# RMS normalisation moved to a broadcast-matmul helper: `spread`, its constants, its call sites and the small-tile pool size

A Trainium2 kernel in Tile, reviewed for correctness before it was run.

## The reference

~~~python
import math
import jax, jax.numpy as jnp
from jax import lax
import numpy as np
D_MODEL = 1024
BATCH = 1
SEQ = 1024
DEPTH = 2
ROPE_THETA = 10000.0
QBLOCK = 128
NORM_EPS = 1e-6
NEG_INF = -1e30
MLA_HEADS = 8
MLA_Q_LORA = 384
MLA_KV_LORA = 256
MLA_NOPE = 64
MLA_ROPE = 32
MLA_V = 64
SWA_HEADS = 8
SWA_KV_HEADS = 2
SWA_HD = 64
SWA_WINDOW = 128
DIFF_HEADS = 4
DIFF_HD = 64
FOX_HEADS = 8
FOX_HD = 64
FORGET_BIAS_MEAN = 3.0
EVEN_WIDTH = MLA_HEADS * MLA_V + SWA_HEADS * SWA_HD
ODD_WIDTH = DIFF_HEADS * 2 * DIFF_HD + FOX_HEADS * FOX_HD
EVEN_SPLITS = [MLA_Q_LORA, MLA_KV_LORA, MLA_ROPE, SWA_HEADS * SWA_HD,
               SWA_KV_HEADS * SWA_HD, SWA_KV_HEADS * SWA_HD, EVEN_WIDTH]
ODD_SPLITS = [DIFF_HEADS * 2 * DIFF_HD, DIFF_HEADS * 2 * DIFF_HD, DIFF_HEADS * 2 * DIFF_HD,
              FOX_HEADS * FOX_HD, FOX_HEADS * FOX_HD, FOX_HEADS * FOX_HD, FOX_HEADS, ODD_WIDTH]
EVEN_IN = sum(EVEN_SPLITS)
ODD_IN = sum(ODD_SPLITS)
kernel_name = 'hybrid_mla_swa_diff_fox_block'
def rmsnorm(x, g):
    xf = x.astype(jnp.float32)
    y = xf * lax.rsqrt(jnp.mean(xf * xf, axis=-1, keepdims=True) + NORM_EPS)
    return (y * g.astype(jnp.float32)).astype(x.dtype)
def split_cols(z, sizes):
    offs = [int(o) for o in np.cumsum(sizes)[:-1]]
    return jnp.split(z, offs, axis=-1)
def rope_tables(seq, dim):
    inv = 1.0 / (ROPE_THETA ** (jnp.arange(0, dim, 2, dtype=jnp.float32) / dim))
    ang = jnp.arange(seq, dtype=jnp.float32)[:, None] * inv[None, :]
    return jnp.cos(ang), jnp.sin(ang)
def apply_rope(x, cos, sin):
    half = x.shape[-1] // 2
    x1, x2 = x[..., :half], x[..., half:]
    c = cos[None, :, None, :].astype(x.dtype)
    s = sin[None, :, None, :].astype(x.dtype)
    return jnp.concatenate([x1 * c - x2 * s, x2 * c + x1 * s], axis=-1)
def causal_block_mask(blk, seq):
    t = blk * QBLOCK + jnp.arange(QBLOCK)
    return jnp.arange(seq)[None, :] <= t[:, None]
def sweep_query_blocks(block_fn, q_arrays):
    b, s = q_arrays[0].shape[0], q_arrays[0].shape[1]
    nblk = s // QBLOCK
    def to_blocks(a):
        return jnp.moveaxis(a.reshape(b, nblk, QBLOCK, *a.shape[2:]), 1, 0)
    xs = (jnp.arange(nblk), tuple(to_blocks(a) for a in q_arrays))
    out = lax.map(lambda args: block_fn(args[0], *args[1]), xs)
    out = jnp.moveaxis(out, 0, 1)
    return out.reshape(b, s, *out.shape[3:])
def mla_attention(q_nope, q_rope, k_nope, k_rope, v):
    seq = k_nope.shape[1]
    scale = (MLA_NOPE + MLA_ROPE) ** -0.5
    def block(blk, qn, qr):
        s = jnp.einsum('bqhd,bkhd->bhqk', qn, k_nope) + jnp.einsum('bqhr,bkr->bhqk', qr, k_rope)
        s = jnp.where(causal_block_mask(blk, seq), s.astype(jnp.float32) * scale, NEG_INF)
        p = jax.nn.softmax(s, axis=-1).astype(v.dtype)
        return jnp.einsum('bhqk,bkhd->bqhd', p, v)
    return sweep_query_blocks(block, (q_nope, q_rope))
def swa_sink_attention(q, k, v, sinks):
    b, s, h, d = q.shape
    kvh = k.shape[2]
    g = h // kvh
    w = SWA_WINDOW
    n = s // w
    qb = q.reshape(b, n, w, kvh, g, d)
    def band(a):
        ap = jnp.pad(a, ((0, 0), (w, 0), (0, 0), (0, 0))).reshape(b, n + 1, w, kvh, d)
        return jnp.concatenate([ap[:, :-1], ap[:, 1:]], axis=2)
    kb, vb = band(k), band(v)
    sc = jnp.einsum('bnqkgd,bnjkd->bnkgqj', qb, kb).astype(jnp.float32) * (d ** -0.5)
    qpos = (jnp.arange(n) * w)[:, None, None] + jnp.arange(w)[None, :, None]
    kpos = (jnp.arange(n) * w - w)[:, None, None] + jnp.arange(2 * w)[None, None, :]
    mask = (kpos <= qpos) & (qpos - kpos < w) & (kpos >= 0)
    sc = jnp.where(mask[None, :, None, None], sc, NEG_INF)
    sink = jnp.broadcast_to(sinks.astype(jnp.float32).reshape(1, 1, kvh, g, 1, 1), sc.shape[:-1] + (1,))
    p = jax.nn.softmax(jnp.concatenate([sc, sink], axis=-1), axis=-1)[..., :-1].astype(v.dtype)
    o = jnp.einsum('bnkgqj,bnjkd->bnqkgd', p, vb)
    return o.reshape(b, s, h, d)
def diff_attention(q1, q2, k1, k2, v, lam):
    seq = k1.shape[1]
    scale = DIFF_HD ** -0.5
    def block(blk, a, c):
        mask = causal_block_mask(blk, seq)
        s1 = jnp.where(mask, jnp.einsum('bqhd,bkhd->bhqk', a, k1).astype(jnp.float32) * scale, NEG_INF)
        s2 = jnp.where(mask, jnp.einsum('bqhd,bkhd->bhqk', c, k2).astype(jnp.float32) * scale, NEG_INF)
        p = (jax.nn.softmax(s1, axis=-1) - lam * jax.nn.softmax(s2, axis=-1)).astype(v.dtype)
        return jnp.einsum('bhqk,bkhe->bqhe', p, v)
    return sweep_query_blocks(block, (q1, q2))
def forgetting_attention(q, k, v, fcum):
    seq = k.shape[1]
    scale = FOX_HD ** -0.5
    f_key = jnp.transpose(fcum, (0, 2, 1))
    def block(blk, qb, fq):
        s = jnp.einsum('bqhd,bkhd->bhqk', qb, k).astype(jnp.float32) * scale
        s = s + jnp.transpose(fq, (0, 2, 1))[..., None] - f_key[:, :, None, :]
        s = jnp.where(causal_block_mask(blk, seq), s, NEG_INF)
        p = jax.nn.softmax(s, axis=-1).astype(v.dtype)
        return jnp.einsum('bhqk,bkhd->bqhd', p, v)
    return sweep_query_blocks(block, (q, fcum))
def even_mixer(h, w_in, q_norm, kv_norm, w_uq, w_ukv, sinks, w_out, rope_lat, rope_head):
    b, s, _ = h.shape
    z = h @ w_in
    z_cq, z_ckv, z_kr, z_sq, z_sk, z_sv, z_gate = split_cols(z, EVEN_SPLITS)
    cos_r, sin_r = rope_lat
    cos_h, sin_h = rope_head
    q = (rmsnorm(z_cq, q_norm) @ w_uq).reshape(b, s, MLA_HEADS, MLA_NOPE + MLA_ROPE)
    q_nope = q[..., :MLA_NOPE]
    q_rope = apply_rope(q[..., MLA_NOPE:], cos_r, sin_r)
    kv = (rmsnorm(z_ckv, kv_norm) @ w_ukv).reshape(b, s, MLA_HEADS, MLA_NOPE + MLA_V)
    k_nope = kv[..., :MLA_NOPE]
    v_mla = kv[..., MLA_NOPE:]
    k_rope = apply_rope(z_kr[:, :, None, :], cos_r, sin_r)[:, :, 0, :]
    o_mla = mla_attention(q_nope, q_rope, k_nope, k_rope, v_mla).reshape(b, s, MLA_HEADS * MLA_V)
    q_s = apply_rope(z_sq.reshape(b, s, SWA_HEADS, SWA_HD), cos_h, sin_h)
    k_s = apply_rope(z_sk.reshape(b, s, SWA_KV_HEADS, SWA_HD), cos_h, sin_h)
    v_s = z_sv.reshape(b, s, SWA_KV_HEADS, SWA_HD)
    o_swa = swa_sink_attention(q_s, k_s, v_s, sinks).reshape(b, s, SWA_HEADS * SWA_HD)
    o = jnp.concatenate([o_mla, o_swa], axis=-1) * jax.nn.silu(z_gate)
    return o @ w_out
def odd_mixer(h, w_in, forget_bias, lam_p, subln, w_out, rope_head, layer):
    b, s, _ = h.shape
    z = h @ w_in
    z_dq, z_dk, z_dv, z_fq, z_fk, z_fv, z_ff, z_gate = split_cols(z, ODD_SPLITS)
    cos_h, sin_h = rope_head
    q = apply_rope(z_dq.reshape(b, s, 2 * DIFF_HEADS, DIFF_HD), cos_h, sin_h).reshape(b, s, DIFF_HEADS, 2, DIFF_HD)
    k = apply_rope(z_dk.reshape(b, s, 2 * DIFF_HEADS, DIFF_HD), cos_h, sin_h).reshape(b, s, DIFF_HEADS, 2, DIFF_HD)
    v_d = z_dv.reshape(b, s, DIFF_HEADS, 2 * DIFF_HD)
    lam_init = 0.8 - 0.6 * math.exp(-0.3 * layer)
    lp = lam_p.astype(jnp.float32)
    lam = jnp.exp(jnp.sum(lp[0] * lp[1])) - jnp.exp(jnp.sum(lp[2] * lp[3])) + lam_init
    o_d = diff_attention(q[:, :, :, 0], q[:, :, :, 1], k[:, :, :, 0], k[:, :, :, 1], v_d, lam)
    o_d = (rmsnorm(o_d, subln) * (1.0 - lam_init)).reshape(b, s, DIFF_HEADS * 2 * DIFF_HD)
    fq = z_fq.reshape(b, s, FOX_HEADS, FOX_HD)
    fk = z_fk.reshape(b, s, FOX_HEADS, FOX_HD)
    fv = z_fv.reshape(b, s, FOX_HEADS, FOX_HD)
    logf = jax.nn.log_sigmoid(z_ff.astype(jnp.float32) + forget_bias.astype(jnp.float32))
    fcum = jnp.cumsum(logf, axis=1)
    o_f = forgetting_attention(fq, fk, fv, fcum).reshape(b, s, FOX_HEADS * FOX_HD)
    o = jnp.concatenate([o_d, o_f], axis=-1) * jax.nn.silu(z_gate)
    return o @ w_out
def setup_inputs(seed: int = 0) -> dict:
    key = jax.random.key(seed)
    ks = jax.random.split(key, 20)
    n_even = (DEPTH + 1) // 2
    n_odd = DEPTH // 2
    def nrm(k, shape, std):
        return std * jax.random.normal(k, shape, jnp.float32)
    return {
        'x': nrm(ks[0], (BATCH, SEQ, D_MODEL), 1.0),
        'c': nrm(ks[1], (BATCH, D_MODEL), 1.0),
        'w_ada': nrm(ks[2], (DEPTH, D_MODEL, 3 * D_MODEL), 0.5 * D_MODEL ** -0.5),
        'b_ada': nrm(ks[3], (DEPTH, 3 * D_MODEL), 0.01),
        'g_pre': 1.0 + nrm(ks[4], (DEPTH, D_MODEL), 0.02),
        'g_post': 1.0 + nrm(ks[5], (DEPTH, D_MODEL), 0.02),
        'ev_w_in': nrm(ks[6], (n_even, D_MODEL, EVEN_IN), D_MODEL ** -0.5),
        'ev_q_norm': 1.0 + nrm(ks[7], (n_even, MLA_Q_LORA), 0.02),
        'ev_kv_norm': 1.0 + nrm(ks[8], (n_even, MLA_KV_LORA), 0.02),
        'ev_w_uq': nrm(ks[9], (n_even, MLA_Q_LORA, MLA_HEADS * (MLA_NOPE + MLA_ROPE)), MLA_Q_LORA ** -0.5),
        'ev_w_ukv': nrm(ks[10], (n_even, MLA_KV_LORA, MLA_HEADS * (MLA_NOPE + MLA_V)), MLA_KV_LORA ** -0.5),
        'ev_sinks': nrm(ks[11], (n_even, SWA_HEADS), 0.5),
        'ev_w_out': nrm(ks[12], (n_even, EVEN_WIDTH, D_MODEL), EVEN_WIDTH ** -0.5),
        'od_w_in': nrm(ks[13], (n_odd, D_MODEL, ODD_IN), D_MODEL ** -0.5),
        'od_forget_bias': FORGET_BIAS_MEAN + nrm(ks[14], (n_odd, FOX_HEADS), 0.5),
        'od_lambda': nrm(ks[15], (n_odd, 4, DIFF_HD), 0.1),
        'od_subln': 1.0 + nrm(ks[16], (n_odd, 2 * DIFF_HD), 0.02),
        'od_w_out': nrm(ks[17], (n_odd, ODD_WIDTH, D_MODEL), ODD_WIDTH ** -0.5),
    }
def reference(x, c, w_ada, b_ada, g_pre, g_post, ev_w_in, ev_q_norm, ev_kv_norm, ev_w_uq, ev_w_ukv,
              ev_sinks, ev_w_out, od_w_in, od_forget_bias, od_lambda, od_subln, od_w_out):
    seq = x.shape[1]
    rope_head = rope_tables(seq, SWA_HD)
    rope_lat = rope_tables(seq, MLA_ROPE)
    cond = jax.nn.silu(c)
    for layer in range(DEPTH):
        mod = cond @ w_ada[layer] + b_ada[layer]
        shift, scale, gate = jnp.split(mod, 3, axis=-1)
        h = rmsnorm(x, g_pre[layer]) * (1.0 + scale[:, None, :]) + shift[:, None, :]
        i = layer // 2
        if layer % 2 == 0:
            y = even_mixer(h, ev_w_in[i], ev_q_norm[i], ev_kv_norm[i], ev_w_uq[i], ev_w_ukv[i],
                           ev_sinks[i], ev_w_out[i], rope_lat, rope_head)
        else:
            y = odd_mixer(h, od_w_in[i], od_forget_bias[i], od_lambda[i], od_subln[i], od_w_out[i],
                          rope_head, layer)
        x = x + gate[:, None, :] * rmsnorm(y, g_post[layer])
    return x
_drawn_inputs = setup_inputs
def setup_inputs(seed=0):
    import zlib
    import numpy as np
    out = dict(_drawn_inputs(seed))
    spreads = {}
    factors = {'b_ada': 3.006,
     'g_pre': 5.278,
     'g_post': 6.526,
     'ev_q_norm': 8.0,
     'ev_kv_norm': 8.0,
     'ev_sinks': 8.0,
     'od_subln': 8.0}
    for name, (base, spread) in spreads.items():
        noise = np.random.default_rng([zlib.crc32(name.encode()), seed]).standard_normal(out[name].shape)
        drawn = base * np.exp(spread * noise) if base else spread * noise
        out[name] = __import__('jax').numpy.asarray(drawn.astype(out[name].dtype))
    for name, factor in factors.items():
        out[name] = (out[name] * factor).astype(out[name].dtype)
    return out
~~~

## The kernel before

This version passed the check below.

Parts that the change does not touch are left out, as marked.

~~~python
import math
from contextlib import ExitStack
import numpy as np
import concourse.bass as bass
import concourse.tile as tile
from concourse import mybir
from concourse._compat import with_exitstack
F32 = mybir.dt.float32
F32R = mybir.dt.float32r
I32 = mybir.dt.int32
BF16 = mybir.dt.bfloat16
AF = mybir.ActivationFunctionType
ALU = mybir.AluOpType
PSUM = bass.MemoryType.PSUM
DRAM = bass.MemoryType.DRAM
NEG = -1.0e30
BIG = 3.0e38
EPS = 1e-6
C = 512
LAM_INIT = 0.8 - 0.6 * math.exp(-0.3 * 1)
SC64 = 64 ** -0.5
SC96 = 96 ** -0.5
PLAN = "xAWWrnWyPAWnAPWnsAPnnmmmmP"
class Trunk:
    BUFS = dict(h=32, wr=3, wh=2, wl=2, wx=6, ad=1, qk=20, v=2, p=5, pt_h=2, pt_l=2, g=4, t=8, x8=2, sm=24)
    def __init__(self, ctx, tc, I, out):
        self.tc, self.nc, self.I, self.out = tc, tc.nc, I, out
        self.ctx = ctx
        self.sb = ctx.enter_context(tc.tile_pool(name="sb", bufs=1))
        self.ps = ctx.enter_context(tc.tile_pool(name="ps", bufs=1, space=PSUM))
        self.dr = ctx.enter_context(tc.tile_pool(name="dr", bufs=1, space=DRAM))
        self.sb2 = None
        self.BUFS = dict(self.BUFS)
        self.n = 0
        d = lambda name, shape: self.dr.tile(shape, F32, name=name, tag=name)
        self.x1d = d("x1d", [2, 128, 8, C])
        self.ogd = d("ogd", [2, 8, 2, 128, C])
        self.gd = d("gd", [8, 2, 128, C])
        self.qd = d("qd", [4, 128, 1024])
        self.qrd = d("qrd", [2, 128, 1024])
        self.kd = d("kd", [4, 128, 1024])
        self.krd = d("krd", [32, 1024])
        self.vd = d("vd", [5, 2, 128, C])
# ... lines 44 to 46 left out
    EARLY = ("h", "wr", "wh", "wl", "t", "x8", "sm", "qk", "g")
    PE = mybir.EngineType.PE
    def t(self, tag, shape, dt=F32, bufs=None, pool=None):
        self.n += 1
        pool = pool or (self.sb if tag in self.EARLY else self.sb2)
        return pool.tile(shape, dt, name=f"{tag}_{self.n}", tag=tag, bufs=bufs or self.BUFS[tag])
    def tmp(self):
        return self.t("t", [128, C])
    def hl(self, tag):
        return self.t(tag, [128, C], F32R), self.t(tag, [128, C], F32R)
    def const(self, name, shape, dt=F32):
        return self.sb.tile(shape, dt, name=name, tag=name, bufs=1)
    PS = dict(S=1, pt=2, pj=2, o=2)
    def psum(self, tag):
        self.n += 1
        return self.ps.tile([128, 1024 if tag == "S" else C], F32, name=f"{tag}_{self.n}", tag=tag, bufs=self.PS[tag])
    def small(self, n=1):
        return self.t("sm", [128, 4])[:, :n]
    def split(self, hi, lo, src, lo_eng=None):
        nc = self.nc
        nc.scalar.activation(hi, src, AF.Copy)
        (lo_eng or nc.vector).tensor_tensor(out=lo, in0=src, in1=hi.bitcast(F32), op=ALU.subtract)
    def weight(self, ap, nk, m=128, pool=None, tags=None, eng=None):
        nc = self.nc
        tags = tags or (("wh", "wl") if pool is None else ("wx", "wx"))
        if ap.shape[-1] < m:
            both = self.t(tags[0], [128, 8, 128], F32R, pool=pool)
            raw = self.t("wr", [128, 8, 64])[:, :nk, :m // 2]
            nc.sync.dma_start(raw, ap)
            self.split(both[:, :nk, :m // 2], both[:, :nk, m // 2:m], raw, nc.gpsimd)
            return both, None
        hi, lo = (self.t(g, [128, 8, 128], F32R, pool=pool) for g in tags)
        for k in range(0, nk, 4):
            s = slice(k, min(nk, k + 4))
            raw = self.t("wr", [128, 4, 128])[:, :s.stop - k, :m]
            nc.sync.dma_start(raw, ap[:, s])
            self.split(hi[:, s, :m], lo[:, s, :m], raw, eng or nc.gpsimd)
# ... lines 84 to 94 left out
    def kstep(self, p, w, k, h, first, last):
# ... lines 96 to 99 left out
        if w[1] is not None:
            nc.tensor.matmul(p, w[1][:, k, :m], h[0], start=False, stop=last)
    def tokens(self, w, nk, h, dense, use):
        nc = self.nc
        for b in range(4):
            p = self.bank(dense)
            s = slice(b * 128, b * 128 + 128)
            for k in range(nk):
                hi, lo = (x[:, 4 * k:4 * k + 4].rearrange("p a m -> p (a m)") for x in w)
                nc.tensor.matmul(p, h[k][0][:, s], hi, start=k == 0, stop=False)
                nc.tensor.matmul(p, h[k][1][:, s], hi, start=False, stop=False)
                nc.tensor.matmul(p, h[k][0][:, s], lo, start=False, stop=k == nk - 1)
                yield 0.65
            use(p, b)
    def project(self, jobs, dense=False, mark=None, load=None, deep=0):
        jobs = list(jobs)
        self.turn_of = -1
        load = load or (lambda j, tags: self.weight(j[0], j[1], j[2], tags=tags))
        ready = []
        def ahead(n):
            while len(ready) <= min(n, len(jobs) - 1):
                k = len(ready)
                ready.append(load(jobs[k], ("p", "p") if deep and k % 2 else None))
        late = []
        for n, (_, _, m, parts, *_) in enumerate(jobs):
            ahead(n + 1 + deep)
            w = ready[n]
            for k0, nk, src, use, *turned in parts:
                for ch in src:
                    if turned:
                        yield from self.tokens(w, nk, src[ch], dense, lambda p, b: use(ch, p, b))
                        continue
                    cols = src[ch][0][0].shape[-1]
                    p = self.bank(dense)[:m, :cols]
                    for kc in range(nk):
                        self.kstep(p, w, k0 + kc, src[ch][kc], kc == 0, kc == nk - 1)
                        yield 0.65 * cols / C
                        if kc == 1 and late:
                            late.pop(0)()
                    f = use(ch, p)
                    if f:
                        late.append(f)
            if mark and mark(n):
                yield ("mark", mark(n))
        for f in late:
            f()
    def squares(self, tiles):
        nc = self.nc
        for i, t in enumerate(tiles):
            s = self.tmp()
            nc.scalar.activation(s, t, AF.Square)
            if i == 0:
                acc = s
            else:
                nc.vector.tensor_tensor(out=acc, in0=acc, in1=s, op=ALU.add)
        return acc
    def rstd(self, s, n, col=None):
        nc = self.nc
        nb = s.shape[-1] // 128
        p = self.psum("pt")
        for b in range(nb):
            nc.tensor.matmul(p[:, b:b + 1], s[:, b * 128:b * 128 + 128], self.ones, start=True, stop=True)
        v, w, y = (self.small(nb) for _ in range(3))
        nc.vector.tensor_scalar(v, p[:, :nb], 1.0 / n, EPS, op0=ALU.mult, op1=ALU.add)
        nc.vector.tensor_scalar(y.bitcast(I32), v.bitcast(I32), -0.5, 1597463007.0, op0=ALU.mult, op1=ALU.add)
        for i in range(3):
            nc.vector.scalar_tensor_tensor(out=w, in0=v, scalar=-0.5, in1=y, op0=ALU.mult, op1=ALU.mult)
            nc.vector.tensor_tensor(out=w, in0=w, in1=y, op=ALU.mult)
            z = col if i == 2 and col is not None else y
            nc.vector.scalar_tensor_tensor(out=z, in0=w, scalar=1.5, in1=y, op0=ALU.add, op1=ALU.mult)
        y = z
        r = self.psum("pt")[:, :nb * 128]
        for b in range(nb):
            nc.tensor.matmul(r[:, b * 128:b * 128 + 128], y[:, b:b + 1].to_broadcast([128, 128]), self.ident,
                             start=True, stop=True)
        return r
    def setup(self):
        nc, I = self.nc, self.I
        self.vecs = self.const("vecs", [128, I["vecs"].shape[1]])
        nc.sync.dma_start(self.vecs, I["vecs"])
        o = 0
        for name, w in VECS:
            setattr(self, "v_" + name, self.vecs[:, o:o + w])
            o += w
        th = self.t("sm8", [128, 8], bufs=1, pool=self.sb)
        self.sc = self.const("sc", [128, 8])
        nc.scalar.activation(th, self.v_c, AF.Tanh, scale=0.5)
        nc.vector.tensor_scalar(th, th, 0.5, 0.5, op0=ALU.mult, op1=ALU.add)
        nc.vector.tensor_tensor(out=self.sc, in0=th, in1=self.v_c, op=ALU.mult)
        self.ones = self.const("ones", [128, 1])
        nc.vector.memset(self.ones, 1.0)
        self.ident = self.const("ident", [128, 128])
        nc.sync.dma_start(self.ident, I["ident"])
    def setup2(self):
        nc, I = self.nc, self.I
        tri = self.tmp()
        nc.sync.dma_start(tri[:, :256], I["masks"])
        self.mask = self.const("mask", [128, 1024], BF16)
        nc.vector.memset(self.mask[:, :896], 0.0)
        nc.vector.tensor_copy(self.mask[:, 896:], tri[:, 128:256])
        self.smask = self.const("smask", [128, 256], BF16)
        nc.vector.tensor_copy(self.smask, tri[:, :256])
        self.identb = self.const("identb", [128, 128], BF16)
        nc.vector.tensor_copy(self.identb, self.ident)
        self.nsink = self.const("nsink", [128, 8])
        nc.vector.tensor_scalar(self.nsink, self.v_sinks, -1.0, None, op0=ALU.mult)
        lp = self.tmp()
        nc.sync.dma_start(lp[:, :256], I["lam"])
        l2 = self.t("sm8", [128, 8], bufs=1, pool=self.sb)
        for i in range(2):
# ... lines 210 to 213 left out
        nc.scalar.activation(l2[:, 0:2], l2[:, 0:2], AF.Exp)
        self.nlam = self.const("nlam", [128, 1])
        nc.vector.scalar_tensor_tensor(out=self.nlam, in0=l2[:, 1:2], scalar=-LAM_INIT, in1=l2[:, 0:1],
                                       op0=ALU.add, op1=ALU.subtract)
        self.subl = self.const("subl", [128, 1])
        nc.vector.tensor_scalar(self.subl, self.v_subln, 1.0 - LAM_INIT, None, op0=ALU.mult)
        self.rc = self.const("rc", [128, 1024])
        self.rs = self.const("rs", [128, 1024])
        nc.sync.dma_start(self.rc, I["rc"])
        nc.sync.dma_start(self.rs, I["rs"])
    def ada(self, l, w, tiles, a, raw):
        nc = self.nc
        n = 128 * len(tiles)
        a = a[:, :n]
        for kc in range(8):
# ... lines 229 to 233 left out
            else:
                nc.scalar.activation(a, r, AF.Copy, scale=self.sc[:, :1])
            yield 1.0
        with self.tc.high_priority(offset=60):
            self.mod_tiles(l, tiles, a)
    def mod_tiles(self, l, tiles, a):
        nc = self.nc
        p = self.psum("pt")
        for j in range(len(tiles)):
            nc.tensor.matmul(p[:, j:j + 1], a[:, j * 128:j * 128 + 128], self.ones, start=True, stop=True)
        runs = []
        for j, t in enumerate(tiles):
            if runs and t == runs[-1][1] + runs[-1][2] and t % 8:
                runs[-1][2] += 1
            else:
# ... lines 249 to 296 left out
    def spill(self, src, dst):
        z = self.tmp()
        self.nc.scalar.activation(z, src, AF.Copy)
        self.nc.scalar.dma_start(dst, z)
    def copied(self, p, z=None):
        z = self.tmp()[:, :p.shape[-1]] if z is None else z
        self.nc.scalar.activation(z, p, AF.Copy)
# ... lines 304 to 320 left out
    def stack_q(self, src):
        nc = self.nc
        out = []
        for hh in range(2):
            r, s = self.rows(hh)
            Q = self.t("qk", [128, C], F32R)
# ... lines 327 to 338 left out
    def stack_k(self, src, at):
        nc = self.nc
        out = []
        for hh in range(2):
            r, s = self.rows(hh)
            L = self.lows()[at + hh]
            K = self.t("qk", [128, C], F32R)
# ... lines 346 to 368 left out
    def room(self, alloc, j, share=0):
# ... lines 370 to 375 left out
        return get
    def soft(self, S, n, add, scale, P, l, init=BIG):
        nc = self.nc
        nm = self.small()
# ... lines 380 to 421 left out
    def causal_groups(self, j, Ps, o, pv, cost, V, h, step=None):
        def group(g):
            k0, k1, last = 2 * g, 2 * g + 1, g == j
            n = 3 if last else 4
            def turn():
# ... lines 427 to 429 left out
                return self.turn([blk(0, k0), blk(1, k0)] + ([] if last else [blk(0, k1)]) + [blk(1, k1)])
            def acc(hl):
                hi, lo = hl
                pv(o(), V(), h, k0, hi, lo, slice(0, 256), slice(0, 256), g == 0, False)
# ... lines 434 to 451 left out
    def causal_items(self, c, h, scores, cost, add, scale, V, done, unit, at, g):
        o, L, steps = [], self.small(4), []
        for j in (2 * c, 2 * c + 1):
            Ps = {}
            S_, P_ = self.room(lambda: self.psum("S"), j, 2), self.room(lambda: self.t("p", [128, 1024]), j, 2)
            def s_op(i, e, Ps=Ps, S_=S_, P_=P_):
                n = 128 * (i + 1)
                S, P = S_(e), P_(e)
# ... lines 460 to 471 left out
    def pipe(self, items):
# ... lines 473 to 488 left out
        while queue:
            cur = queue[0]
            G, unit = cur[1], cur[4]
            for gi, (turn, tc_, acc, ac) in enumerate(G):
# ... lines 493 to 511 left out
                if prev:
                    yield from prev()
                def prev(acc=acc, st=st, ac=ac * unit, end=cur[2] if gi == len(G) - 1 else None):
                    acc(st)
                    if end:
                        f = end()
# ... lines 518 to 532 left out
    def load_v(self, n):
        V = self.t("v", [128, 8, 2, 2, 64], F32R)
        for ch in range(2):
            z = self.tmp()
            self.nc.sync.dma_start(z, self.vd[n, ch])
            self.v_split(z, ch, V, 2, self.nc.gpsimd)
        return V
    def even_first(self, h, tables):
        nc, I = self.nc, self.I
        cn, kn = [[], []], [[], []]
        sq, rq, rk = {}, {}, {}
        rkc = self.const("rkc", [128, 8])
        def keep(i, n, g, dst, rs, col=None):
            def use(ch, p):
                hi, lo = self.hl("qk")
                dst[ch].append((hi, lo))
                s = self.tmp()
                nc.scalar.activation(s, p, AF.Square)
                nc.scalar.activation(hi, p, AF.Copy, scale=g[:, i:i + 1])
                nc.vector.scalar_tensor_tensor(out=lo, in0=p, scalar=g[:, i:i + 1], in1=hi.bitcast(F32),
                                               op0=ALU.mult, op1=ALU.subtract)
                if i == 0:
                    sq[n, ch] = s
                else:
                    nc.gpsimd.tensor_tensor(out=sq[n, ch], in0=sq[n, ch], in1=s, op=ALU.add)
                if i == n - 1:
                    return lambda: rs.__setitem__(ch, self.copied(self.rstd(sq[n, ch], 128 * n, col and col[:, 4 * ch:4 * ch + 4]), self.t("g", [128, C])))
            return use
        def kr(ch, p):
            cs = slice(ch * C, ch * C + C)
            a, b, mk = self.tmp(), self.tmp(), self.tmp()
            nc.sync.dma_start(mk, I["mk"][:, cs])
            nc.vector.tensor_tensor(out=a, in0=p, in1=mk, op=ALU.mult)
            nc.sync.dma_start(b[0:64], a[64:128])
            nc.gpsimd.tensor_tensor(out=a[0:64], in0=a[0:64], in1=b[0:64], op=ALU.add)
            nc.sync.dma_start(mk[0:32], a[32:64])
            nc.gpsimd.tensor_tensor(out=a[0:32], in0=a[0:32], in1=mk[0:32], op=ALU.add)
            nc.sync.dma_start(self.krd[:, cs], a[0:32])
        half = {}
        def qrope(w):
            def use(ch, p):
                mc, ms = tables
                cs = slice(ch * C, ch * C + C)
                t = self.tmp()
                nc.vector.tensor_tensor(out=t, in0=p, in1=rq[ch], op=ALU.mult)
                half[w, ch] = t
                if w == 1:
                    za, zb = half[0, ch], t
                    t0, t1 = self.tmp(), self.tmp()
                    nc.vector.tensor_tensor(out=t0, in0=za, in1=ms[:, cs], op=ALU.mult)
                    nc.gpsimd.tensor_tensor(out=t1, in0=zb, in1=ms[:, cs], op=ALU.mult)
# ... lines 584 to 590 left out
        def to(d, r):
            def use(ch, p):
                z = self.tmp()
                nc.vector.tensor_tensor(out=z, in0=p, in1=r[ch], op=ALU.mult)
                nc.sync.dma_start(d[:, ch * C:ch * C + C], z)
            return use
        def v(ch, p, b):
            z = self.tmp()
            nc.scalar.activation(z, p, AF.Copy, scale=rkc[:, 4 * ch + b:4 * ch + b + 1])
            nc.scalar.dma_start(self.vd[0:4, ch, :, 128 * b:128 * b + 128].rearrange("u p f -> p u f"),
                                z.rearrange("p (u f) -> p u f", u=4))
        w, wl = I["wev"], I["wl"]
        hh = {0: h[0], 1: h[1]}
        full = lambda n, use: (w[n], 8, 128, [(0, 8, hh, use)])
        jobs = [full(10 + i, keep(i, 3, self.v_qn, cn, rq)) for i in range(3)]
        jobs += [full(13 + i, keep(i, 2, self.v_kvn, kn, rk, rkc)) for i in range(2)]
# ... lines 607 to 610 left out
        for u in range(4):
            jobs += [(wl[u], 5, 128, [(0, 3, cc, to(self.qd[u], rq)), (3, 2, kk, to(self.kd[u], rk))])]
        return jobs
    def gate_job(self, h, wn, n):
# ... lines 615 to 636 left out
    def latent_items(self):
# ... lines 638 to 641 left out
        for n, (hd, c) in enumerate(order):
            u, hh = divmod(hd, 2)
            if (hh, c) == (0, 0):
                yield ("need", f"g{u}")
                V = Vn
# ... lines 647 to 659 left out
    def load_twice(self, n, c, hh, keys=False):
# ... lines 661 to 665 left out
        Z = self.t("qk", [128, C], F32R)
# ... lines 667 to 670 left out
    def window_items(self):
# ... lines 672 to 676 left out
        V = self.load_v(4)
# ... lines 678 to 690 left out
    def window_item(self, u, c, hh, qs, ks, V, g):
# ... lines 692 to 717 left out
        def group(jj):
            j = 2 * c + jj
            def turn():
# ... lines 721 to 723 left out
                return self.turn([b(1), b(2), b(3)] + ([b(0)] if j else []))
            def acc(hl):
                hi, lo = hl
                if jj == 0:
# ... lines 728 to 738 left out
    def odd_unit(self, u, h):
# ... lines 740 to 743 left out
        def tiles(name):
            if name not in st:
                st[name] = [None, None]
            return st[name]
        def qk(name):
            def use(ch, p):
                src = self.rope(p, ch) if diff else p
                tiles(name)[ch] = self.stack_q(src) if name == "q" else self.stack_k(src, u % 2 * 4 + ch * 2)
            return use
        def v(ch, p):
            if ch == 0:
                st["V"] = self.t("v", [128, 8, heads, 2, 128 // heads], F32R)
            z, V = self.copied(p), st["V"]
            return lambda: self.v_split(self.turn_tokens(z), ch, V, heads, nc.vector)
        def g(ch, p):
            t = self.t("g", [128, C])
# ... lines 760 to 762 left out
        first = (0, 4, 8, 24) if diff else (12, 16, 20, 28)
        jobs = [lambda chs, f=f, use=use: (I["wod"][f + e], 8, 128, [(0, 8, {c: h[c] for c in chs}, use)])
                for f, use in zip(first, (qk("q"), qk("k"), v, g))]
        return jobs, lambda: (self.diff_items if diff else self.forget_items)(u, st)
    def diff_items(self, u, st):
        nc = self.nc
        for c in range(2):
            o, L, steps = [], self.small(4), []
            for j in (2 * c, 2 * c + 1):
                Ps, maps = {}, {}
                S_, P_ = ([self.room(f, j, s) for _ in range(2)]
                          for f, s in ((lambda: self.psum("S"), 0), (lambda: self.t("p", [128, 1024]), 2)))
                def s_op(e, i, m, c=c, Ps=Ps, maps=maps, S_=S_, P_=P_, L=L, steps=steps):
                    n = 128 * (i + 1)
                    S, P = S_[m](e), P_[m](e)
                    self.scores([a[m] for a in st["q"][:i // 4 + 1]], [a[m] for a in st["k"][:i // 4 + 1]], i, (0, i + 1),
                                S=S)
# ... lines 780 to 788 left out
                        nc.vector.scalar_tensor_tensor(out=P1[:, :n], in0=P[:, :n], scalar=l, in1=P1[:, :n],
                                                       op0=ALU.mult, op1=ALU.add)
                        Ps[e] = P1
                        if i % 4 == 3:
                            self.to_rows(L, self.rd[1, u, c, 0])
                def get(jj=j % 2, o=o):
                    if not o:
                        o.append(self.psum("o"))
                    return o[0][:, jj * 256:jj * 256 + 256]
                def step(c=c, steps=steps):
                    t = self.tmp()
                    nc.sync.dma_start(t, self.rd[1, u, c, 0:1, :].to_broadcast([128, C]))
                    steps.append(t)
                def done(c=c, o=o, steps=steps):
                    z, s = self.tmp(), self.tmp()
                    nc.vector.tensor_tensor(out=z, in0=o[0], in1=steps[0], op=ALU.mult)
                    nc.scalar.activation(s, z, AF.Square)
                    def later():
                        r = self.rstd(s, 128)
                        nc.vector.scalar_tensor_tensor(out=z, in0=z, scalar=self.subl, in1=r, op0=ALU.mult, op1=ALU.mult)
                        nc.gpsimd.tensor_tensor(out=z, in0=z, in1=st["g"][c], op=ALU.mult)
                        nc.sync.dma_start(self.ogd[1, u, c], z)
                    return later
                yield ([(lambda e=e, i=i, m=m, f=s_op: f(e, i, m), 0.108 * (i + 1))
                        for e, i in enumerate((2 * j, 2 * j + 1)) for m in range(2)],
                       self.causal_groups(j, Ps, get, self.pv128, 0.162, lambda: st["V"], 0, step if j % 2 else None),
                       done if j % 2 else None, 1, 1 / 16.5)
    def forget_sums(self, h):
        nc = self.nc
        last = self.const("flast", [8, 1])
        state = {}
        def use(ch, p):
            z, a, f = self.tmp()[:8], self.tmp()[:8], self.tmp()[:8]
            nc.scalar.activation(z, p[:8], AF.Identity, bias=self.v_fb[:8])
            nc.vector.tensor_tensor(out=z, in0=z, in1=p[32:40], op=ALU.add)
            nc.scalar.activation(a, z, AF.Abs)
            nc.scalar.activation(a, a, AF.Tanh, scale=0.5)
            nc.vector.tensor_scalar(a, a, 0.5, 0.5, op0=ALU.mult, op1=ALU.add)
            nc.scalar.activation(a, a, AF.Ln)
# ... lines 828 to 835 left out
    def forget_items(self, u, st):
        nc = self.nc
        fb = []
        for hh in range(2):
            t = self.t("x8", [128, 1024])
            hd = 2 * (u - 4) + hh
            nc.sync.dma_start(t, self.fd[hd:hd + 1, :].to_broadcast([128, 1024]))
            fb.append(t)
        for c in range(2):
            for hh in range(2):
# ... lines 846 to 848 left out
                def done(o, c=c, hh=hh):
                    self.finish64(o, hh, st["g"][c], (1, u, c))
                    return ("mark", "odd0") if (u, c, hh) == (7, 0, 1) else None
                yield from self.causal_items(c, hh, scores, 0.108, lambda n, f=fb[hh]: f[:, :n], SC64, lambda: st["V"], done,
                                             1 / 26, (1, u, c), st["g"][c])
    def odd_items(self, units):
        for u, (_, make) in enumerate(units):
            yield ("need", f"u{u}")
            yield from make()
            yield ("mark", f"a{u}")
    def mix_out(self, l, ch, dense, needs={}, parts=1):
        nc = self.nc
        src = []
        tile = {}
        def raws(u):
            if ch == 0:
                z = self.t("h", [128, C])
            elif l == 0 or u < 4:
                tag, n = ("x8", 2) if l == 0 else ("v", 4)
                if u % n == 0:
                    tile[0] = self.t(tag, [128, n * C])
                z = tile[0][:, u % n * C:u % n * C + C]
            else:
                z = self.t("g", [128, C]) if u < 6 else self.tmp()
            nc.sync.dma_start(z, self.ogd[l, u, ch])
            return z
        for u in range(8):
            if u in needs:
                yield ("need", needs[u])
            hi, lo = self.hl("h")
            self.split(hi, lo, raws(u))
            src.append((hi, lo))
        n = C // parts
        kept = {}
        def load(j, tags):
            ft = j[4]
            if ft not in kept:
                w = self.weight(j[0], 8, 128, self.end if parts > 1 and (2 <= ft < 7 or part) else None, tags, nc.vector if parts > 1 else nc.gpsimd)
                if parts == 1 or ft < 2:
                    return w
                kept[ft] = w
            return kept[ft]
        for part in range(parts):
            ys = {}
            acc = self.t("qk", [128, C])[:, :n]
            cols = slice(part * n, part * n + n)
            order = range(8)[::-1 if part else 1]
            def use(i, p, ys=ys, acc=acc, order=order):
                y = self.t("qk" if dense or i == 7 else "h", [128, C])[:, :n]
                s = self.tmp()[:, :n] if ys else acc
                nc.scalar.activation(s, p, AF.Square, scale=0.5)
                nc.scalar.activation(y, p, AF.Copy, scale=self.mod[l][:, 16 + i:17 + i])
                if ys:
                    (nc.vector if dense or len(ys) == 7 else nc.gpsimd).tensor_tensor(out=acc, in0=acc, in1=s, op=ALU.add)
                ys[i] = y
            part_src = [(hi[:, cols], lo[:, cols]) for hi, lo in src]
            yield from self.project([(self.I["wout"][l, ft], 8, 128, [(0, 8, {ft: part_src}, use)], ft) for ft in order],
                                    dense, load=load, deep=int(dense and l == 0))
            self.outs[l, ch, part] = [ys[ft] for ft in range(8)], acc
            yield ("mark", f"part{part}")
    def residual(self, l, ch, part, parts, xin, xout):
        nc = self.nc
        ys, acc = self.outs[l, ch, part]
        n = C // parts
        cols = slice(part * n, part * n + n)
        tag, w = ("x8", 1024) if l == 0 else ("h", C)
        m = w // n
        r = self.rstd(acc, 1024)
        if parts == 1:
            r = self.copied(r)
        for ft, y in enumerate(ys):
            at = ft % m
            if at == 0:
                xx = self.t(tag, [128, m * n]).rearrange("p (a t) -> p a t", t=n)
                nc.sync.dma_start(xx, xin[ch, :, ft:ft + m, cols])
            x = xx[:, at]
            nc.vector.tensor_tensor(out=y, in0=y, in1=r, op=ALU.mult)
            (nc.gpsimd if ft % 2 else nc.vector).tensor_tensor(out=y, in0=y, in1=x, op=ALU.add)
            nc.sync.dma_start(xout[ch, :, ft, cols], y)
        return ys
    @staticmethod
    def drain(g):
        for _ in g:
            pass
    @staticmethod
    def weave(main, fill):
        marks = set()
        side = [[main, 0.0], [fill, 0.0]]
        def step(k):
            x = next(side[k][0], None)
            if x is None:
                side[k][0] = None
            elif isinstance(x, float):
# ... lines 942 to 944 left out
            else:
                while x[1] not in marks:
                    assert side[1 - k][0] is not None, x
                    step(1 - k)
        while side[0][0] or side[1][0]:
            live = [k for k in range(2) if side[k][0]]
            step(min(live, key=lambda k: side[k][1]))
    @staticmethod
    def scaled(g, f):
# ... lines 954 to 964 left out
    def run(self):
        nc, I = self.nc, self.I
        self.setup()
        self.mod = [self.const(f"mod{l}", [128, 24]) for l in range(2)]
        h = [[], []]
        tables = []
        first = self.even_first(h, tables)
        self.outs, self.halves, self.low = {}, {}, []
        with self.tc.tile_pool(name="early", bufs=1) as early:
            xs = [[], []]
            def load_x(ch):
                for kc in range(8):
                    x = self.t("t" if (ch, kc) == (1, 7) else "h", [128, C])
                    nc.sync.dma_start(x, I["x"][ch, :, kc])
                    xs[ch].append(x)
            raw = lambda: self.t("raw", [128, C], bufs=10, pool=early)
            ws, banks, done = [], [], []
            rs = {}
            q = 0
            for step in PLAN:
                if step in "xy":
                    load_x("xy".index(step))
                elif step in "rs":
                    ch = "rs".index(step)
                    rs[ch] = self.copied(self.rstd(self.squares(xs[ch]), 1024))
                elif step == "A":
                    tiles = [2 * q, 2 * q + 1, 8 + 2 * q, 9 + 2 * q]
                    self.drain(self.ada(0, lambda kc: I["wadaa"][q, kc], tiles,
                                        self.t("acc", [128, C], bufs=2, pool=early), raw))
                    q += 1
                elif step == "W":
                    j = first[len(ws)]
                    ws.append(self.weight(j[0], 8, 128, early if len(ws) > 1 else None))
                    banks.append(self.bank(True) if len(banks) < 5 else self.psum("o"))
                    done.append(0)
                elif step == "n":
                    with self.tc.high_priority(offset=60):
                        for kc in range(len(h[0]), min(8, 2 * q)):
                            h[0].append(self.pre_norm(0, kc, xs[0][kc], rs[0]))
                elif step == "m":
                    for kc in range(len(h[1]), min(8, len(h[1]) + 2, len(h[0]))):
                        h[1].append(self.pre_norm(0, kc, xs[1][kc], rs[1]))
                else:
                    for n, (w, p) in enumerate(zip(ws, banks)):
                        for kk in range(done[n], len(h[0])):
                            self.kstep(p, w, kk, h[0][kk], kk == 0, kk == 7)
                        done[n] = len(h[0])
            K = len(ws)
            for name in ("mc", "ms"):
                tables.append(self.t("x8", [128, 1024]))
                nc.sync.dma_start(tables[-1], I[name])
            late = [first[n][3][0][3](0, banks[n]) for n in range(K)]
            for kc in range(len(h[1]), 8):
                h[1].append(self.pre_norm(0, kc, xs[1][kc], rs[1]))
            for n in range(K):
                p = self.bank(True)
# ... lines 1021 to 1028 left out
        self.sb2 = ctx.enter_context(self.tc.tile_pool(name="sb2", bufs=1))
# ... lines 1030 to 1035 left out
        def v(ch, p):
            z = self.copied(p)
            return lambda: self.spill(self.turn_tokens(z), self.vd[4, ch])
        hh = {0: h[0], 1: h[1]}
        full = lambda n, use: (I["wev"][n], 8, 128, [(0, 8, hh, use)])
        def fill():
            yield ("mark", "g0")
            yield ("mark", "g1")
            jobs = [(full(1, v), None), (full(0, ropes(0)), "kv"), (self.gate_job(h, 17, 2), "g2")]
            for u in range(4):
                jobs += [(full(2 + u, ropes(1 + u)), None), (self.gate_job(h, 6 + u, 4 + u), f"q{u}")]
                if u == 0:
                    jobs.append((self.gate_job(h, 18, 3), "g3"))
            yield from self.scaled(self.both(self.project([j for j, _ in jobs], mark=lambda n: jobs[n][1]), behind, 0.2),
                                   1 / 120)
            self.drain(behind)
            yield from self.scaled(self.mix_out(0, 0, False, {0: "latent0", 1: "latent1", 2: "latent2", 3: "latent3", 4: "window0"}), 1 / 41.6)
        def main():
            n = 0
            win = self.window_items()
            for x in self.latent_items():
                yield x
                if isinstance(x[0], str):
                    continue
                n += 1
                for _ in range({25: 1, 26: 1, 27: 2, 28: 1, 29: 1, 30: 2, 31: 2}.get(n, 0)):
                    for y in win:
                        yield y
                        if not isinstance(y[0], str):
                            break
            yield from win
        self.weave(self.pipe(main()), fill())
        h = [[], []]
        def to_odd(ch):
            ys = self.residual(0, ch, 0, 1, I["x"], self.x1d)
            r = self.copied(self.rstd(self.squares(ys), 1024))
            for kc, y in enumerate(ys):
                h[ch].append(self.pre_norm(1, kc, y, r))
        second = self.mix_out(0, 1, True)
        next(second)
        to_odd(0)
        self.drain(second)
        to_odd(1)
        units = [self.odd_unit(u, h) for u in range(8)]
        units[3][0].append(lambda chs: self.forget_sums(h))
        j0, j1 = units[0][0], units[1][0]
        self.drain(self.project([j([0]) for j in j0 + j1], dense=True))
        self.drain(self.project([j([1]) for j in j0], dense=True))
        def fill_odd():
            yield ("mark", "u0")
            for u in range(1, 8):
                if u > 1:
                    yield ("need", f"a{u - 2}")
                jobs = [j([0, 1]) for j in units[u][0]]
# ... lines 1090 to 1094 left out
        self.weave(self.pipe(self.odd_items(units)), fill_odd())
        second = self.mix_out(1, 1, True, parts=2)
        next(second)
        ctx.close()
        with self.tc.tile_pool(name="end", bufs=1) as self.end:
            self.BUFS["wx"] = 12
            self.residual(1, 0, 0, 1, self.x1d, self.out)
            for x in second:
                if isinstance(x, tuple):
                    self.residual(1, 1, int(x[1][4:]), 2, self.x1d, self.out)
VECS = [("c", 8), ("bada", 48), ("gpre", 16), ("gpost", 16), ("qn", 3), ("kvn", 2), ("subln", 1), ("fb", 1),
# ... lines 1106 to 1109 left out
def _tiles(w, cols):
    K = w.shape[0]
# ... lines 1112 to 1120 left out
def _layout(i):
# ... lines 1122 to 1162 left out
    out["rc"] = np.tile(c.T, (4, 1)).astype(f)
    out["rs"] = np.tile(np.concatenate([-s.T, s.T]), (2, 1)).astype(f)
    c, s = _rope(32)
    out["mc"] = np.tile(c.T, (8, 1)).astype(f)
    out["ms"] = np.tile(s.T, (8, 1)).astype(f)
    out["mk"] = np.tile(np.concatenate([c.T, c.T, -s.T, s.T]), (2, 1)).astype(f)
# ... lines 1169 to 1172 left out
def kernel(**inputs):
# ... lines 1174 to 1178 left out
    for name, a in _layout(inputs).items():
        a = np.ascontiguousarray(a)
        arrays[f"in_{name}_dram"] = a
        aps[name] = nc.dram_tensor(f"in_{name}_dram", a.shape, mybir.dt.from_np(a.dtype), kind="ExternalInput").ap()
    out = nc.dram_tensor("out_0_dram", (2, 128, 8, C), F32, kind="ExternalOutput").ap()
# ... lines 1184 to 1189 left out
~~~

## The change

The change replaces the long column-wise reciprocal-square-root path in `rstd` with a shorter one. A matmul against a constant 1/n column, broadcast to 128 columns, both sums the squares over partitions and spreads the mean to every partition; one Vector instruction then finishes the factor at full width. The squares are split into float32r high and low parts to keep precision. The 384-wide query norm shares the 1/128 constant, with sqrt(3) folded into `v_qn` and 3·EPS into the bias, and `rstd` stays only where the column form `rkc` is needed.

~~~diff
--- before.py
+++ after.py
@@ -21,9 +21,9 @@
 SC64 = 64 ** -0.5
 SC96 = 96 ** -0.5
 PLAN = "xAWWrnWyPAWnAPWnsAPnnmmmmP"
 class Trunk:
-    BUFS = dict(h=32, wr=3, wh=2, wl=2, wx=6, ad=1, qk=20, v=2, p=5, pt_h=2, pt_l=2, g=4, t=8, x8=2, sm=24)
+    BUFS = dict(h=32, wr=3, wh=2, wl=2, wx=6, ad=1, qk=20, v=2, p=5, pt_h=2, pt_l=2, g=4, t=8, x8=2, sm=22)
     def __init__(self, ctx, tc, I, out):
         self.tc, self.nc, self.I, self.out = tc, tc.nc, I, out
         self.ctx = ctx
         self.sb = ctx.enter_context(tc.tile_pool(name="sb", bufs=1))
@@ -152,8 +152,20 @@
                 acc = s
             else:
                 nc.vector.tensor_tensor(out=acc, in0=acc, in1=s, op=ALU.add)
         return acc
+    def spread(self, s, n, out=None):
+        nc = self.nc
+        w = s.shape[-1]
+        hi, lo = (self.t("t", [128, C], F32R)[:, :w] for _ in range(2))
+        self.split(hi, lo, s)
+        one = self.shares[:, :1] if n == 1024 else self.shares[:, 1:]
+        p = self.psum("pt")[:, :w]
+        for i, x in enumerate((hi, lo)):
+            nc.tensor.matmul(p, one.to_broadcast([128, 128]), x, start=i == 0, stop=i == 1)
+        out = p if out is None else out
+        nc.vector.tensor_scalar(out, p, 3 * EPS if n == 384 else EPS, -0.5, op0=ALU.add, op1=ALU.mult)
+        return out
     def rstd(self, s, n, col=None):
         nc = self.nc
         nb = s.shape[-1] // 128
         p = self.psum("pt")
@@ -187,8 +199,12 @@
         nc.vector.tensor_scalar(th, th, 0.5, 0.5, op0=ALU.mult, op1=ALU.add)
         nc.vector.tensor_tensor(out=self.sc, in0=th, in1=self.v_c, op=ALU.mult)
         self.ones = self.const("ones", [128, 1])
         nc.vector.memset(self.ones, 1.0)
+        self.shares = self.const("shares", [128, 2], F32R)
+        for i, n in enumerate((1024, 128)):
+            nc.scalar.activation(self.shares[:, i:i + 1], self.ones, AF.Copy, scale=1.0 / n)
+        nc.vector.tensor_scalar(self.v_qn, self.v_qn, 3.0 ** 0.5, None, op0=ALU.mult)
         self.ident = self.const("ident", [128, 128])
         nc.sync.dma_start(self.ident, I["ident"])
     def setup2(self):
         nc, I = self.nc, self.I
@@ -554,10 +570,12 @@
                 if i == 0:
                     sq[n, ch] = s
                 else:
                     nc.gpsimd.tensor_tensor(out=sq[n, ch], in0=sq[n, ch], in1=s, op=ALU.add)
+                if i == n - 1 and col is None:
+                    return lambda: rs.__setitem__(ch, self.spread(sq[n, ch], 128 * n, self.t("g", [128, C])))
                 if i == n - 1:
-                    return lambda: rs.__setitem__(ch, self.copied(self.rstd(sq[n, ch], 128 * n, col and col[:, 4 * ch:4 * ch + 4]), self.t("g", [128, C])))
+                    return lambda: rs.__setitem__(ch, self.copied(self.rstd(sq[n, ch], 128 * n, col[:, 4 * ch:4 * ch + 4]), self.t("g", [128, C])))
             return use
         def kr(ch, p):
             cs = slice(ch * C, ch * C + C)
             a, b, mk = self.tmp(), self.tmp(), self.tmp()
@@ -803,9 +821,9 @@
                     z, s = self.tmp(), self.tmp()
                     nc.vector.tensor_tensor(out=z, in0=o[0], in1=steps[0], op=ALU.mult)
                     nc.scalar.activation(s, z, AF.Square)
                     def later():
-                        r = self.rstd(s, 128)
+                        r = self.spread(s, 128)
                         nc.vector.scalar_tensor_tensor(out=z, in0=z, scalar=self.subl, in1=r, op0=ALU.mult, op1=ALU.mult)
                         nc.gpsimd.tensor_tensor(out=z, in0=z, in1=st["g"][c], op=ALU.mult)
                         nc.sync.dma_start(self.ogd[1, u, c], z)
                     return later
@@ -912,11 +930,9 @@
         n = C // parts
         cols = slice(part * n, part * n + n)
         tag, w = ("x8", 1024) if l == 0 else ("h", C)
         m = w // n
-        r = self.rstd(acc, 1024)
-        if parts == 1:
-            r = self.copied(r)
+        r = self.spread(acc, 1024, self.tmp() if parts == 1 else None)
         for ft, y in enumerate(ys):
             at = ft % m
             if at == 0:
                 xx = self.t(tag, [128, m * n]).rearrange("p (a t) -> p a t", t=n)
@@ -985,9 +1001,9 @@
                 if step in "xy":
                     load_x("xy".index(step))
                 elif step in "rs":
                     ch = "rs".index(step)
-                    rs[ch] = self.copied(self.rstd(self.squares(xs[ch]), 1024))
+                    rs[ch] = self.spread(self.squares(xs[ch]), 1024, self.tmp())
                 elif step == "A":
                     tiles = [2 * q, 2 * q + 1, 8 + 2 * q, 9 + 2 * q]
                     self.drain(self.ada(0, lambda kc: I["wadaa"][q, kc], tiles,
                                         self.t("acc", [128, C], bufs=2, pool=early), raw))
@@ -1067,9 +1083,9 @@
         self.weave(self.pipe(main()), fill())
         h = [[], []]
         def to_odd(ch):
             ys = self.residual(0, ch, 0, 1, I["x"], self.x1d)
-            r = self.copied(self.rstd(self.squares(ys), 1024))
+            r = self.spread(self.squares(ys), 1024, self.tmp())
             for kc, y in enumerate(ys):
                 h[ch].append(self.pre_norm(1, kc, y, r))
         second = self.mix_out(0, 1, True)
         next(second)
~~~

## The check

The check is the build for the chip, then a run in the instruction-level simulator with its race detector on. The run must end, and the outputs must be finite and agree with the reference within bounds. The ways it can end:

A. it passes
B. a data race: two accesses to the same memory (SBUF, PSUM or DRAM) that nothing orders, a PSUM bank conflict among them
C. a semaphore race: a wait that different increments can meet, or an increment or clear that is not ordered with a wait and can change what the wait sees
D. deadlock or hang: instructions wait on each other for ever, whether the build finds the cycle, the simulator stops, or the run times out
E. NaN or inf turns up in an output or on the way
F. wrong values: finite, but they differ from the reference by more than the check allows
G. a read of memory that was never written or still holds another tile's data, or an access out of bounds
H. the build refuses the kernel: no space, an operand or instruction that the hardware rules do not allow, or a check of the builder such as low-precision accumulation
I. the chip stops the program with an error

## The review, before the run

**Numerics of `spread` (least trust).** The matmul part is right. `one.to_broadcast([128, 128])` as stationary operand gives every output partition the sum over partitions of s/n, and the `hi` and `lo` passes form one start/stop group in one bank. For n = 384 the 1/128 share yields 3·mean. Adding 3·EPS and folding sqrt(3) into `v_qn` is exact, provided the last step is a power of -1/2.

The last step is `nc.vector.tensor_scalar(out, p, ..., -0.5, op0=ALU.add, op1=ALU.mult)`. That computes -0.5·(mean + eps). It is not (mean + eps)^-0.5, and no later line takes a root. The old `rstd` used -0.5 as a multiplier only inside its integer seed and Newton steps, and those steps are absent here. Every caller multiplies the result in directly, so the factor has the wrong sign and grows with the mean square.

**Size of the error, layer 0.**
- x has mean square about 1, so r is about -0.5 where about 1 is wanted. With `g_pre` near 5.3, h has rms about 2.7.
- The query factor is about -0.5·3·7.6 ≈ -11. The scores reach thousands, but softmax subtracts its maximum and stays finite.
- V on the MLA side is about 8, because that norm still uses `rstd`. After the gate and `w_out`, y is about 11 and its mean square about 120, so r is about -60.
- With gate times `g_post` around 2, x1 is on the order of 1e3.

**Size of the error, layer 1.**
- In `to_odd`, r is about -0.5·1e6. With `g_pre`, h is about 1e9 to 1e10.
- In the diff branch, z is about 6e9 and z² about 3.6e19, so r is about -1.8e19. Then z·subl·r is about 5e29.
- Multiplying by `st["g"][c]`, itself about 1e10, passes the fp32 limit of 3.4e38.
- Even where that product survives, `nc.scalar.activation(s, p, AF.Square, scale=0.5)` in `mix_out` squares values far above 1.8e19 and gives inf. The margin is many decades, so a factor of ten in x1 does not rescue it.
- An inf then enters `split`, where `lo = src - hi` is inf - inf = NaN. This holds for `ogd` in `mix_out` and for `acc` in `spread`. The broadcast matmul carries the NaN to all partitions, and `residual` writes it to `out`.

**PSUM.** `spread` takes one `pt` bank where `rstd` takes two. With `out=None` the Vector engine rewrites the bank in place in fp32, and callers read it as the only PSUM tensor input. Width is 512 or 256 fp32, within one 2 KiB bank. Tile orders the matmul, the rewrite and the readers. Safe.

**Slots of tag `t` (8).** Each call adds `hi` and `lo`.
- Early phase, around `spread` for `s`: x(1,7), rs[0], acc, hi, lo and out make 6.
- Late `keep` callbacks: four `sq` tiles, hi and lo, with the result going to `g`.
- Diff `later`: z, s, hi, lo, the next `steps` tile and one or two tiles from the fill side.

These counts fit, though parts of the woven code are not shown.

**Slots of tag `sm` (24 to 22).** `rstd` takes three and is now called for the kv norm only, so demand falls. The two freed slots appear to pay for `shares`, so SBUF space should hold.

**Dtypes and operands.** `shares`, `hi` and `lo` are written as F32R by their producers, and both matmul operands are F32R. The in1 view is `hi.bitcast(F32)`, as in existing calls. The stride-0 stationary operand follows the one in `rstd`. Safe.

**Initialisation and order.** `shares` is filled from `ones` after its memset. `v_qn` is scaled in place after the `vecs` load and before `keep` reads it. The squares in `keep` come from raw `p`, so sqrt(3) is not counted twice. Safe.

**Races and semaphores.** No manual synchronisation is added, and all accesses go through Tile tiles.

Chances: A 1%, B 1%, C 0%, D 3%, E 79%, F 11%, G 1%, H 4%, I 0%.

Forecast: E

## The result

The version produced NaN or inf.

~~~text
NonfiniteError: t_1706_7781 has 32830 nonfinite elements, 50.0946044921875%
~~~

## Why

**The fault.** `spread` is meant to return the reciprocal root of the mean square. Its matmuls leave the mean square in `p`, or three times it for the 384-wide norm. The finishing line is `nc.vector.tensor_scalar(out, p, 3 * EPS if n == 384 else EPS, -0.5, op0=ALU.add, op1=ALU.mult)`. That evaluates -0.5·(mean + eps). The constant -0.5 belongs in an exponent, but `op1` multiplies by it. No caller takes a root afterwards.

The old `rstd` did take the root. Its -0.5 stood in the integer seed line and in three Newton steps, where multiplying is correct. None of those steps is in `spread`.

**How a finite mistake becomes nonfinite.** A true factor falls as the rows grow; this one rises with their square. Each norm that calls `spread` therefore turns magnitude a into about a³/2 before its gain, and the 384-wide one into about five times that; the kv norm still uses `rstd`.

- Layer 0: x has mean square near 1, so h, apart from its shift, comes out only about half size and negated. By the estimates in the review, y is near 11, its factor near -60, and x1 near 1e3.
- `to_odd`: the factor is near -5e5, so h and the projections reach about 3e9 to 1e10.
- Diff branch: z² is about 1e19 or more, so the factor is about -5e18 or beyond. `self.subl` is near 5, so z·subl·r is about 7e28 to 2.5e30. Multiplying by a gate of 3e9 to 1e10 gives 2e38 to 2.5e40, against an fp32 limit of 3.4e38.
- If that product survives, squaring in `mix_out` overflows by many decades.

**The message.** The count fits a full tile of tag `t`: 128·512 is 65536, and 32830/65536 is 50.0946044921875%. The line `nc.gpsimd.tensor_tensor(out=z, in0=z, in1=st["g"][c], op=ALU.mult)` writes such a tile. A silu gate is near zero for large negative inputs and large for positive ones, so about half of the products overflowing there would agree with the percentage. That is a fit, not a proof.

**What is not settled.** The number in `t_1706_7781` cannot be tied to a line, because `self.n` also counts allocations in code left out above. The gate's construction is left out too. Another tile of tag `t`, such as a spread part or a square, is not excluded. No run isolates the operator, so the cause rests on the arithmetic.

**Repair (not run).** No repair is shown. The smallest would be one operator, if the builder accepts it: `op1=ALU.pow` in place of `op1=ALU.mult`. It gives (mean + eps)^-0.5, and for n = 384 (3·mean + 3·eps)^-0.5, which the sqrt(3) in `v_qn` corrects, up to rounding. Every other constant in the change fits that reading. If the builder accepts it, it addresses the cause and does not merely silence the check.

Nothing shown confirms that the builder accepts that operator here, or that its accuracy suffices. If not, `spread` needs another root, such as the seed and Newton lines of `rstd`. The other way back is to undo the whole change, the `v_qn` scaling and `sm=22` included, which gives the version that passed.

**Not involved.** Nothing shown puts the fault in the high/low split, the `shares` constants, the broadcast stationary operand, the sqrt(3) scaling, the in-place PSUM write or `sm=22`.

## On a chip

Yes: the instruction asks for an add and then a multiply, so a chip would compute the same wrong factor, and the result would be wrong even where nothing overflowed. This rests on the code and on the Trainium skill's VectorE page, which gives the engine fp32 arithmetic; no chip run is shown.

## The review in hindsight

The review was right, and named both the line and the letter. The deciding step was to evaluate the two operators of the last `tensor_scalar` literally: "That computes -0.5·(mean + eps). It is not (mean + eps)^-0.5, and no later line takes a root." Comparing this with `rstd`, where -0.5 is a legitimate multiplier inside Newton steps, showed that the familiar constant did not excuse the line.

The second useful step was carrying magnitudes through both layers instead of stopping at wrong values. That is what separated E from F.

One step was thin: on the review's numbers the product with the gate is about 5e39, and slightly smaller magnitudes bring it to about the fp32 limit. The review covered this by going on to the squares. The stated margin of many decades holds for the squares in `mix_out`, not for that product. The review also treated the gate as one magnitude and did not consider that a silu gate vanishes on its negative side, which bears on how much of a tile would overflow.

## What to carry to other kernels

When a multi-step reciprocal root is replaced by a single fused instruction, evaluate its operators on one number: a mean square of 4 must give 0.5. A -0.5 can be an exponent or a Newton multiplier, and the operator beside it, with the lines around it, tells which. When a normalisation factor is wrong, carry the magnitudes through every later layer, because a factor that grows with its input can turn a finite error into overflow.
